# A change to a kernel

A Trainium2 kernel in Tile for eight cores. Each change is traced through the code before it is run; then its result is given, and at the end why.

## The inputs

From the reference program:

~~~python
D_MODEL = 1024
BATCH = 1
SEQ = 256
DEPTH = 2
HEAD_DIM = 64
A_HEADS = 8
A_KV_RANK = 128
IDX_HEADS = 4
IDX_DIM = 64
IDX_TOPK_MAX = 256
B_HEADS = 8
C_HEADS = 16
MOBA_BLOCK = 256
MOBA_TOPK = 3
Q_BLOCK = 128
D_FF = -(-8 * D_MODEL // (3 * 256)) * 256
DEEPNORM_ALPHA = (2 * DEPTH) ** 0.25
DEEPNORM_BETA = (8 * DEPTH) ** -0.25
EVEN_IN = A_HEADS * HEAD_DIM + A_KV_RANK + IDX_HEADS * IDX_DIM + IDX_DIM + IDX_HEADS + 3 * B_HEADS * HEAD_DIM
ODD_IN = 3 * C_HEADS * HEAD_DIM
NEG = -1e30
kernel_name = "hybrid_dsa_stickbreak_moba_deepnorm"
_drawn_inputs = setup_float32
def setup_float32(seed: int = 0) -> dict:
    key = jax.random.key(0)
    ks = jax.random.split(key, 16)
    n_even = (DEPTH + 1) // 2
    n_odd = DEPTH // 2
    f32 = jnp.float32
    nrm = lambda k, shp, s: jax.random.normal(k, shp, f32) * s
    return {
        "x": jax.random.normal(ks[0], (BATCH, SEQ, D_MODEL), f32),
        "even_w_in": nrm(ks[1], (n_even, D_MODEL, EVEN_IN), D_MODEL ** -0.5),
        "even_kv_norm": 1.0 + nrm(ks[2], (n_even, A_KV_RANK), 0.05),
        "even_w_uk": nrm(ks[3], (n_even, A_HEADS, HEAD_DIM, A_KV_RANK), A_KV_RANK ** -0.5),
        "even_w_uv": nrm(ks[4], (n_even, A_HEADS, A_KV_RANK, HEAD_DIM), A_KV_RANK ** -0.5),
        "even_w_out": nrm(ks[5], (n_even, D_MODEL, D_MODEL), D_MODEL ** -0.5 * DEEPNORM_BETA),
        "odd_w_in": nrm(ks[6], (n_odd, D_MODEL, ODD_IN), D_MODEL ** -0.5),
        "odd_w_out": nrm(ks[7], (n_odd, D_MODEL, D_MODEL), D_MODEL ** -0.5 * DEEPNORM_BETA),
        "ln_mix_g": 1.0 + nrm(ks[8], (DEPTH, D_MODEL), 0.05),
        "ln_mix_b": nrm(ks[9], (DEPTH, D_MODEL), 0.02),
        "ffn_gate": nrm(ks[10], (DEPTH, D_MODEL, D_FF), D_MODEL ** -0.5),
        "ffn_up": nrm(ks[11], (DEPTH, D_MODEL, D_FF), D_MODEL ** -0.5),
        "ffn_down": nrm(ks[12], (DEPTH, D_FF, D_MODEL), D_FF ** -0.5 * DEEPNORM_BETA),
        "ln_ffn_g": 1.0 + nrm(ks[13], (DEPTH, D_MODEL), 0.05),
        "ln_ffn_b": nrm(ks[14], (DEPTH, D_MODEL), 0.02),
    }
def setup_float32(seed=0):
    import zlib
    import numpy as np
    out = dict(_drawn_inputs(seed))
    spreads = {}
    factors = {'even_kv_norm': 8.0}
    for name, (base, spread) in spreads.items():
        noise = np.random.default_rng([zlib.crc32(name.encode()), seed]).standard_normal(out[name].shape)
        drawn = base * np.exp(spread * noise) if base else spread * noise
        out[name] = __import__('jax').numpy.asarray(drawn.astype(out[name].dtype))
    for name, factor in factors.items():
        out[name] = (out[name] * factor).astype(out[name].dtype)
    return out
def setup_inputs():
    return {k: jnp.asarray(v).astype(jnp.bfloat16) for k, v in setup_float32(0).items()}
~~~

## The kernel

This version passes the check below. Parts that the changes do not touch are left out, as marked.

~~~python
import numpy as np
import ml_dtypes
import concourse.bass as bass
from concourse import mybir
AF = mybir.ActivationFunctionType
ALU = mybir.AluOpType
AX = mybir.AxisListType
BF = mybir.dt.bfloat16
F32 = mybir.dt.float32
NEG = -1e30
SELV = -3e38
ALPHA = 4 ** 0.25
ALL = ("core_a", "core_b", "hbm")
RG = [list(range(8))]
def input_shard_spec():
    return {
        "even_w_uk": (None, ALL, None, None),
        "even_w_uv": (None, ALL, None, None),
        "ffn_gate": (None, None, ALL),
        "ffn_up": (None, None, ALL),
    }
def _consts():
    bf = ml_dtypes.bfloat16
    q = np.arange(128)
    causal = np.where(q[None, :] <= q[:, None], 0.0, NEG)
    strict = np.where(q[None, :] < q[:, None], 0.0, NEG)
    shared = np.concatenate([causal, strict], axis=1).astype(np.float32).astype(bf)
    aug = np.zeros((8, 2, 3 * 128 + 256), np.float32)
# ... lines 29 to 36 left out
    aug = aug.astype(bf)
# ... lines 38 to 49 left out
def kernel(tc, ins, outs):
    nc = tc.nc
    V, A, G, T = nc.vector, nc.scalar, nc.gpsimd, nc.tensor
# ... lines 53 to 59 left out
    E = mybir.EngineType
    with tc.sbuf_pool(name="sb", bufs=1) as P, tc.psum_pool(name="ps", bufs=6) as PP, \
            tc.manual_schedule(engines={E.PE, E.Activation, E.DVE, E.Pool, E.SP}):
        def ps(dt=F32):
            return PP.tile([128, 512 if dt == F32 else 1024], dt, name="psb", tag="ps", bufs=6)
        def ps_y():
            return [PP.tile([128, 512], F32, name="psy", tag="py", bufs=2) for _ in range(2)]
        def sb(shape, dt, name, **kw):
            return P.tile(shape, dt, name=name, **kw)
        def gate(d, on):
            if on is not None:
                tc.add_manual_dep(d.ins, on.ins.name, mybir.DependencyInfo(mybir.DependencyClass.Sync, mybir.DependencyReason.DATA), reason="gate")
        def ld(dst, src, on=None):
            gate(nc.sync.dma_start(out=dst, in_=src), on)
        zt = sb([128, 512], BF, "zt")
        V.memset(zt[:], 0.0)
        idt = sb([128, 128], BF, "idt")
        ident = idt[:]
        G.memset(ident, 0.0)
        G.affine_select(out=ident, in_=ident, pattern=[[-1, 128]], compare_op=ALU.not_equal, fill=1.0, base=0, channel_multiplier=1)
        aug = sb([128, 640], BF, "aug")
# ... lines 81 to 94 left out
        dd = sb([128, 43], F32, "dd")
        ld(dd[:], d_d[:, :])
        cmt = sb([32, 256], F32, "cmt")
# ... lines 98 to 100 left out
        def ldg(dst, src):
            nc.gpsimd.dma_start(out=dst, in_=src)
        rows = sb([65, 128], BF, "rows")
        for i, nm in enumerate(("ln_mix_g", "ln_mix_b", "ln_ffn_g", "ln_ffn_b")):
# ... lines 105 to 120 left out
        wg = [sb([128, 8, 352], BF, "wg%d" % l) for l in range(2)]
        wu = [sb([128, 8, 352], BF, "wu%d" % l) for l in range(2)]
        wd = [sb([128, 3, 1024], BF, "wd%d" % l) for l in range(2)]
        wo = sb([128, 8, 3, 128], BF, "wo")
        def load_wout(l, i, on=None):
            if l == 0:
                a, b = i // 4, i % 4
                src = ins["even_w_out"][0][512 * a:512 * a + 512, :].rearrange("(c p) f -> p c f", p=64)
                ld(wout[0][64 * a:64 * a + 64, 2 * b:2 * b + 2], src[:, 2 * b:2 * b + 2], on)
            else:
                ld(wout[1][:, 2 * i:2 * i + 2], ins["odd_w_out"][0].rearrange("(c p) f -> p c f", p=128)[:, 2 * i:2 * i + 2], on)
        def load_gu(l, j, on=None):
            ld((wg, wu)[j][l][:], ins[("ffn_gate", "ffn_up")[j]][l].rearrange("(c p) f -> p c f", p=128), on)
        def load_wd(l, on=None):
            for k in range(3):
                n = 128 if k < 2 else 96
                ld(wd[l][0:n, k, :], ins["ffn_down"][l, bass.ds(pid_s * 352 + 128 * k, n), :], on)
        def load_wo(j, on=None):
            ld(wo[:, :, j, :], wodd[0].rearrange("(c p) f -> p c f", p=128)[:, :, bass.ds(pid_s * 128 + 1024 * j, 128)], on)
        causal = cst[:, 0:128]
        strict = cst[:, 128:256]
        o1 = sb([128, 128], BF, "o1")
# ... lines 143 to 152 left out
        neghalf = sb([128, 256], F32, "neghalf")
        G.memset(neghalf[:], -0.5)
        sc = [sb([128, 128 * (t + 1) + 1], F32, "sc%d" % t) for t in range(2)]
# ... lines 156 to 159 left out
        hr = [[sb([128, 8, 4, 32], BF, "hr%d_%d" % (l, f)) for f in range(2)] for l in range(3)]
        sr = [sb([128, 8, 32], F32, "sr%d" % l) for l in range(3)]
        mr = [sb([2, 8, 32], BF, "mr%d" % l) for l in range(3)]
# ... lines 163 to 165 left out
        with tc.collective(replica_groups=RG, shared_outs=shared, sems=26) as cc:
            sems = list(cc.sems)
            def bcast(dst, src, **kw):
                s = sems.pop(0)
                inc = cc.remote_dma_broadcast_einops(dst, src, remote_sem=s, **kw)
                dd_ = dst.to_physical() if isinstance(dst, bass.MultiPartitionAP) else dst
                cc.wait_inc(s, inc, acquire=[dd_])
            def warm(n, cols=256):
                pz = ps()
                for _ in range(n):
                    T.matmul(pz[:, 0:cols], lhsT=zt[:, 0:128], rhs=zt[:, 0:cols], start=True, stop=True)
# ... lines 177 to 193 left out
            pw = ps()
            pk = ps()
            for c in range(8):
                T.matmul(pk[0:68, 0:256], lhsT=wi[:, c, 256:324], rhs=xT[:, c, :], start=(c == 0), stop=(c == 7))
            for g in range(2):
                for h in range(2):
                    for c in range(4 * g, 4 * g + 4):
                        T.matmul(pq[:, 32 * h:32 * h + 32], lhsT=wi[:, c, 128 * h:128 * h + 128], rhs=xqT[:, c, :],
                                 start=(c == 0 and h == 0), stop=(c == 7), skip_group_check=True)
            ki = sb([64, 256], F32, "ki")
            V.tensor_copy(ki[:], pk[0:64, 0:256])
            wq = sb([68, 4, 2, 16], F32, "wq")
            V.tensor_tensor(wq[64:68],
                            pk[64:68, 0:256].rearrange("p (t q) -> p t q", t=2)[:, :, bass.ds(pid_v * 16, 16)].unsqueeze(1).broadcast_to([4, 4, 2, 16]),
                            dd[64:68, 38:42].unsqueeze(2).unsqueeze(3).broadcast_to([4, 4, 2, 16]), ALU.mult)
            pi = ps()
            T.matmul(pi[0:32, 0:256], lhsT=dd[0:32, 0:32], rhs=cmt[:, 0:256], start=True, stop=False)
            qi = sb([64, 128], F32, "qi")
            qiv = qi[:].rearrange("p (a b q) -> p a b q", a=2, b=2)
            for b in range(2):
                A.copy(qiv[:, :, b, :], pq[64 * b:64 * b + 64, 0:64].rearrange("p (a q) -> p a q", a=2))
            pd = ps()
            T.matmul(pd[:, 0:256], lhsT=qi[:], rhs=ki[:], start=True, stop=True)
            T.matmul(pw[:, 0:1], lhsT=wq[64:68].rearrange("p h t q -> p (h t q)"), rhs=dd[64:68, 42:43], start=True, stop=True)
            wl = sb([128, 1], F32, "wl")
            V.tensor_copy(wl[:], pw[:, 0:1])
            rl = sb([128, 256], F32, "rl")
            V.tensor_scalar(rl[:], pd[:, 0:256], 0.0, wl[:], ALU.max, ALU.mult)
            pr = ps(BF)
            T.transpose(pr[:, 0:65], rows[:], ident[0:65, 0:65])
            T.matmul(pi[0:32, 0:256], lhsT=dd[:, 0:32], rhs=rl[:], start=False, stop=True)
            T.transpose(pr[:, 128:192], wuk[:], ident[0:64, 0:64])
            work = sb([32, 256], F32, "work")
            lnv = sb([128, 65], F32, "lnv")
            A.copy(lnv[:], pr[:, 0:65])
            lnb = sb([128, 65], BF, "lnb")
            A.copy(lnb[:], pr[:, 0:65])
            wukT = sb([128, 64], BF, "wukT")
            A.activation(wukT[:], pr[:, 128:192], AF.Copy, scale=lnv[:, 64:65])
            wuvg = sb([128, 64], BF, "wuvg")
            A.activation(wuvg[:], wuv[:], AF.Copy, scale=lnv[:, 64:65])
# ... lines 235 to 241 left out
            for t in range(2):
                A.activation(csq[:], pc[:, 128 * t:128 * t + 128], AF.Square, scale=128 ** -0.5, accum_out=css[:, t:t + 1])
            A.activation(css[:, 2:4], css[:, 0:2], AF.Sqrt, bias=eps6[:])
            A.preload_act_table(AF.Exp)
            m8 = sb([32, 8, 8], F32, "m8")
            for i in range(8):
                src = work[:] if i else pi[0:32, 0:256]
                V.max(m8[:, i, :], src)
                V.match_replace(work[:], m8[:, i, :], src, SELV)
                if i == 2:
                    V.reciprocal(css[:, 4:6], css[:, 2:4])
            for i in range(7):
                load_wout(0, i)
            pen = sb([32, 256], BF, "pen")
            pen_i = V.tensor_scalar(pen[:], work[:], -2e38, NEG, ALU.is_gt, ALU.mult)
            p1 = ps()
            for c in range(8):
# ... lines 259 to 275 left out
            for t in range(2):
                K = 128 * (t + 1)
# ... lines 278 to 287 left out
            for t in range(2):
                K = 128 * (t + 1)
# ... lines 290 to 298 left out
            for t in range(2):
                for c in range(8):
                    T.matmul(pv[:, 64 * t:64 * t + 64], lhsT=xT[:, c, 128 * t:128 * t + 128], rhs=wb[:, c, 3, :],
                             start=(c == 0), stop=(c == 7))
            A.copy(vb[:].rearrange("p t d -> p (t d)"), pv[:, 0:128])
            xoT = sb([128, 8, 32], BF, "xoT")
            A.copy(xoT[:], xT[:, :, bass.ds(pid_a * 32, 32)])
            for t in (1, 0):
                bcast(penr[t][:], pen[16 * t:16 * t + 16, :], repeat="R q k -> S (R q) k")
            load_wout(0, 7, pen_i)
            load_gu(0, 0, pen_i)
            class Rows:
                def __init__(self, gi, w, nm):
                    self.gi, self.w, self.n, self.nm, self.c, self.p = gi, w, w.shape[-1], nm, 0, None
                def do(self, k):
                    if self.p is None:
                        self.p = ps()
                    for c in range(self.c, self.c + k):
                        T.matmul(self.p[0:2, 0:self.n], lhsT=lnb[:, self.gi + c:self.gi + c + 17:16], rhs=self.w[:, c], start=(c == 0), stop=(c == 7))
                    self.c += k
                    return self
                def rows(self):
                    cr = sb([2, self.n], BF, "cr" + self.nm)
                    A.copy(cr[:], self.p[0:2, 0:self.n])
                    return cr
            def logits(qT, kT, si, t, close):
                K = 128 * (t + 1)
                lg = ps()
                T.matmul(lg[:, 0:K], lhsT=aug[:, 128 * si:128 * si + 128], rhs=aug[:, 384:384 + K], start=True, stop=False)
                T.matmul(lg[:, K - 128:K], lhsT=ident, rhs=causal, start=False, stop=False)
                T.matmul(lg[:, 0:K], lhsT=qT[:, 128 * t:128 * t + 128], rhs=kT[:, 0:K], start=False, stop=close)
                return lg
            def sm_max(lg, t, nm):
                K = 128 * (t + 1)
                nm_ = sb([128, 4], F32, "nm" + nm)
                mx = V.tensor_reduce(nm_[:, 0:1], lg[:, 0:K], AX.X, ALU.max, negate=True)
                p = sb([128, K], BF, "p" + nm)
                A.activation(p[:], lg[:, 0:K], AF.Exp, bias=nm_[:, 0:1], accum_out=nm_[:, 1:2])
                return nm_, p, mx
            def sm_diag(nm_, nm):
                V.reciprocal(nm_[:, 2:3], nm_[:, 1:2])
                dg = sb([128, 128], BF, "dg" + nm)
                V.tensor_scalar(dg[:], ident, nm_[:, 2:3], None, ALU.mult)
                return dg
            def sm_pT(p, dg, t, pTt, eng):
                lo = ps()
                for j in range(t + 1):
                    T.matmul(lo[:, 128 * j:128 * j + 128], lhsT=p[:, 128 * j:128 * j + 128], rhs=dg[:], start=True, stop=True)
                dst = pTt[:, t:2 * t + 1, :].rearrange("p a b -> p (a b)")
                (A.copy if eng is A else V.tensor_copy)(dst, lo[:, 0:128 * (t + 1)])
            def pv_t(pO, po0, v_of, pTt, t):
                for j in range(t + 1):
                    T.matmul(pO[po0:po0 + 64, 128 * t:128 * t + 128], lhsT=v_of(j), rhs=pTt[:, t + j, :],
                             start=(j == 0), stop=(j == t))
            lgs = [logits(q2[64:128], k2[64:128], 0, t, False) for t in range(2)]
            def residual(py, hT):
                for f in range(2):
                    hf = hT[:, 4 * f:4 * f + 4, :].rearrange("p c t -> p (c t)")
                    T.matmul(py[f][:, 0:128], lhsT=ahi, rhs=hf, start=True, stop=False, skip_group_check=True)
                    T.matmul(py[f][:, 0:128], lhsT=alo, rhs=hf, start=False, stop=False, skip_group_check=True)
            py = ps_y()
            residual(py, xoT[:])
            ost = sb([128, 256], BF, "ost")
            pT = [sb([128, 3, 128], BF, "pTs%d" % i) for i in range(2)]
            r0g = Rows(0, wg[0], "0g")
            r0u = Rows(0, wu[0], "0u")
            warm(2)
            scs = []
            for t in range(2):
                K = 128 * (t + 1)
                u = sticks[t]
                a = sb([128, K], BF, "a%d" % t)
                scs.append(a)
                V.tensor_tensor_scan(sc[t][:, 0:K][:, ::-1], u[:, ::-1], neghalf[:, 0:K], 1.0, ALU.mult, ALU.max)
                if t == 0:
                    V.tensor_tensor(a[:], sc[t][:, 1:K + 1], sc[t][:, 0:K], ALU.subtract)
            sm = [None, None]
            for t in (1, 0):
                K = 128 * (t + 1)
                T.matmul(lgs[t][:, 0:K], lhsT=ident, rhs=penr[t][:, 0:K], start=False, stop=True)
                sm[t] = sm_max(lgs[t], t, "a%d" % t)
            V.tensor_tensor(scs[1][:], sc[1][:, 1:257], sc[1][:, 0:256], ALU.subtract)
            warm(2)
            pA = ps()
            for t in range(2):
                for j in range(t + 1):
                    T.matmul(pA[:, 128 * (t + j):128 * (t + j) + 128], lhsT=scs[t][:, 128 * j:128 * j + 128], rhs=ident,
                             start=True, stop=True)
            A.copy(pT[0][:].rearrange("p a b -> p (a b)"), pA[:, 0:384])
            dgs = [None, None]
            for t in (1, 0):
                dgs[t] = sm_diag(sm[t][0], "a%d" % t)
            sm_pT(sm[1][1], dgs[1], 1, pT[1], V)
            sm_pT(sm[0][1], dgs[0], 0, pT[1], A)
            pOb = ps()
            for t in range(2):
                pv_t(pOb, 64, lambda j: vb[:, j, :], pT[0], t)
            pO = ps()
            pO1 = ps()
            pv_t(pO1, 0, lambda j: ve[:, j, :], pT[1], 1)
            pv_t(pO, 0, lambda j: ve[:, j, :], pT[1], 0)
            A.copy(ost[64:128, :], pOb[64:128, 0:256])
            V.tensor_copy(ost[0:64, 128:256], pO1[0:64, 128:256])
            o_i = V.tensor_copy(ost[0:64, 0:128], pO[0:64, 0:128])
            load_gu(0, 1, o_i)
            bcast(orv[0][:], ost[:].rearrange("p (s t) -> p s t", s=8), rearrange="R p S t -> S p R t")
            r0g.do(8)
            crs = [r0g.rows()]
            A.preload_act_table(AF.Sqrt)
            def out_proj(py, o8, w):
                ms = []
                for f in range(2):
                    for c in range(4):
                        for r in range(8):
                            m = T.matmul(py[f][:, 32 * c:32 * c + 32], lhsT=w[:, r, 128 * (4 * f + c):128 * (4 * f + c) + 128],
                                         rhs=o8[:, r, :], start=False, stop=(r == 7), skip_group_check=True)
                            ms.append(m)
                return ms
            def norm_halves(py, gi, i, y_first=False):
                nm = "%d" % i
                yg = [sb([128, 4, 32], BF, "yg%s_%d" % (nm, f)) for f in range(2)]
                y12 = sb([128, 8, 2, 32], BF, "y12" + nm)
                pv4 = [py[f][:, 0:128].rearrange("p (c t) -> p c t", c=4) for f in range(2)]
                for f in range(2):
                    def gy():
                        V.tensor_tensor(yg[f][:], pv4[f], lnv[:, gi + 4 * f:gi + 4 * f + 4].unsqueeze(2).broadcast_to([128, 4, 32]), ALU.mult)
                    if not y_first:
                        gy()
                        bcast(hr[i][f][:], yg[f][:], repeat="R p c t -> S p R c t")
                    A.copy(y12[:, 4 * f:4 * f + 4, 0, :], pv4[f])
                    A.activation(y12[:, 4 * f:4 * f + 4, 1, :], pv4[f], AF.Square)
                    if y_first:
                        gy()
                return yg, y12, pv4
            def norm_rstd(y12, veps, nm):
                st = ps()
                for c in range(8):
                    T.matmul(st[:, 0:64], lhsT=o1024, rhs=y12[:, c].rearrange("p a t -> p (a t)"), start=(c == 0), stop=(c == 7))
                w = sb([128, 6, 32], F32, "lnw" + nm)
                stt = sb([128, 32], F32, "stt" + nm)
# ... lines 439 to 453 left out
            w_i = []
            def norm_send(py, gi, veps, i, fill):
                yg, y12, pv4 = norm_halves(py, gi, i)
                ve5 = None
                if veps is not None:
                    ve5 = sb([128, 32], F32, "ve5%d" % i)
                    V.tensor_scalar(ve5[:], veps, 1e-5, None, ALU.mult)
                w, stt, msr = norm_rstd(y12, None if ve5 is None else ve5[:], "%d" % i)
                bcast(mr[i][:], msr[:], repeat="R p t -> S p R t")
                bcast(sr[i][:], stt[:], repeat="R p t -> S p R t")
                fill()
                A.preload_act_table(AF.Exp)
                return pv4, w, stt
            def norm_residual(st3, gi, i, scaled):
                pv4, w, stt = st3
                nm = "%d" % i
                h = sb([128, 8, 32], BF, "h" + nm)
                xm = sb([128, 8, 32], F32, "xm" + nm)
                bb = sb([128, 8, 32], F32, "bb" + nm)
                def bc(t_):
                    return t_.unsqueeze(1).broadcast_to([128, 8, 32])
                gb = [lnv[:, gi + 16 * j:gi + 16 * j + 8].unsqueeze(2).broadcast_to([128, 8, 32]) for j in range(2)]
                for f in range(2):
                    V.tensor_tensor(xm[:, 4 * f:4 * f + 4, :], pv4[f], w[:, 0, :].unsqueeze(1).broadcast_to([128, 4, 32]), ALU.subtract)
                V.tensor_tensor(xm[:], xm[:], gb[0], ALU.mult)
                if scaled:
                    V.tensor_tensor(bb[:], bc(w[:, 3, :]), gb[1], ALU.mult)
                    V.tensor_tensor(h[:], xm[:], bb[:], ALU.add)
                else:
                    V.tensor_tensor(xm[:], xm[:], bc(stt[:]), ALU.mult)
                    V.tensor_tensor(h[:], xm[:], gb[1], ALU.add)
                return h
            def ffn_mains(l, i, k):
                n = 128 if k < 2 else 96
                pg = ps()
                first = None
                for g in range(2):
                    for (w, o) in ((wg[l], 0), (wu[l], 256)):
                        for c in range(4 * g, 4 * g + 4):
                            m = T.matmul(pg[0:n, o:o + 256], lhsT=w[:, c, 128 * k:128 * k + n], rhs=hr[i][g][:, :, c % 4, :],
                                         start=(c == 0 and o == 0), stop=False, skip_group_check=True)
                return pg, m
            def ffn(l, i, st3, gi, crs, ru, fill):
                pgs, hids = [], []
                def mains(k):
                    pg, m = ffn_mains(l, i, k)
                    pgs.append(pg)
                    return m
                mains(0)
                h = norm_residual(st3, gi, i, True)
                rstd = sr[i][:]
                m2 = mr[i][:].rearrange("p r t -> p (r t)")
                def corr(k):
                    n = 128 if k < 2 else 96
                    for j in range(2):
                        T.matmul(pgs[k][0:n, 256 * j:256 * j + 256], lhsT=crs[j][:, 128 * k:128 * k + n], rhs=m2, start=False, stop=True, skip_group_check=True)
                gss, ths = [], []
                def act1(k):
                    n = 128 if k < 2 else 96
                    gs = sb([128, 256], F32, "gs%d" % k)
                    th = sb([128, 256], F32, "th%d" % k)
                    V.tensor_tensor(gs[0:n].rearrange("p (r t) -> p r t", r=8), pgs[k][0:n, 0:256].rearrange("p (r t) -> p r t", r=8), rstd[0:n], ALU.mult)
                    A.activation(th[0:n], gs[0:n], AF.Tanh, scale=0.5)
                    gss.append(gs)
                    ths.append(th)
                def act2(k):
                    n = 128 if k < 2 else 96
                    V.scalar_tensor_tensor(gss[k][0:n], ths[k][0:n], 1.0, gss[k][0:n], ALU.add, ALU.mult)
                def act3(k):
                    n = 128 if k < 2 else 96
                    hid = sb([128, 256], BF, "hid%d_%d" % (l, k))
                    V.scalar_tensor_tensor(hid[0:n], gss[k][0:n], 0.5, pgs[k][0:n, 256:512], ALU.mult, ALU.mult)
                    hids.append(hid)
                ru.do(8 - ru.c)
                crs.append(ru.rows())
                mains(1)
                corr(0)
                corr(1)
# ... lines 532 to 541 left out
                act3(2)
                pp = [ps() for _ in range(4)]
                for k in range(3):
                    n = 128 if k < 2 else 96
                    for c in range(8):
                        T.matmul(pp[c // 2][:, 256 * (c % 2):256 * (c % 2) + 256], lhsT=wd[l][0:n, k, 128 * c:128 * c + 128],
                                 rhs=hids[k][0:n, :], start=(k == 0 and c % 2 == 0), stop=(k == 2), skip_group_check=True)
                for b in range(4):
                    part = sb([128, 8, 2, 32], BF, "part%d" % b)
                    p_i = (V.tensor_copy if b % 2 else A.copy)(part[:], pp[b][:].rearrange("p (c s t) -> p s c t", c=2, s=8))
                    bcast(fr[l][b][:], part[:].rearrange("p s c t -> p s (c t)"), rearrange="R p S f -> S p R f")
                if l == 0:
                    load_gu(1, 1, p_i)
                A.preload_act_table(AF.Sqrt)
                py = ps_y()
                residual(py, h[:])
                fill()
                for b in range(4):
                    for r in range(8):
                        T.matmul(py[b // 2][:, 64 * (b % 2):64 * (b % 2) + 64], lhsT=ident, rhs=fr[l][b][:, r, :],
                                 start=False, stop=(r == 7), skip_group_check=True)
                return py
            ms = out_proj(py, orv[0], wout[0])
            st3 = norm_send(py, 0, None, 0, lambda: r0u.do(6))
            load_wd(0, w_i[0])
            for j in range(3):
                load_wo(j, w_i[0])
            load_gu(1, 0, w_i[0])
            crq = []
            def fill0():
                crq.append(Rows(32, wo[:].rearrange("p c j d -> p c (j d)"), "1q").do(8).rows())
            py = ffn(0, 0, st3, 0, crs, r0u, fill0)
            crq = crq[0]
            st3 = norm_send(py, 32, st3[1][:, 2, :], 1, lambda: warm(2))
            for j in range(4):
                load_wout(1, j, w_i[1])
            rs1 = sr[1][:]
            units = [(h, t) for t in (1, 0) for h in range(2)]
            pqk = ps()
            pjv = ps()
            pj = [pqk[:, 0:256], pqk[:, 256:512], pjv[:, 0:256]]
            def qkv(j, cs):
                for c in cs:
                    T.matmul(pj[j], lhsT=wo[:, c, j, :], rhs=hr[1][c // 4][:, :, c % 4, :],
                             start=(c == 0 and j != 1), stop=False, skip_group_check=True)
            def qkv_corr(j):
                T.matmul(pj[j], lhsT=crq[:, 128 * j:128 * j + 128], rhs=m2, start=False, stop=True, skip_group_check=True)
            for g in range(2):
                for j in range(3 - g):
                    qkv(j, range(4 * g, 4 * g + 4))
            m2 = mr[1][:].rearrange("p r t -> p (r t)")
            qkv_corr(0)
            qkv_corr(1)
            lg4 = []
            for (h, t) in units:
                K = 128 * (t + 1)
                lg = ps()
                T.matmul(lg[:, 0:K], lhsT=aug[:, 128 * (1 + h):128 * (2 + h)], rhs=aug[:, 384:384 + K], start=True, stop=False)
                T.matmul(lg[:, K - 128:K], lhsT=ident, rhs=causal, start=False, stop=False)
                lg4.append(lg)
            qkv(2, range(4, 8))
            qkv_corr(2)
            qT = sb([128, 256], BF, "qT1")
            kT = sb([128, 256], BF, "kT1")
            vT = sb([128, 256], BF, "vT1")
            def v8(t_):
                return t_.rearrange("p (r t) -> p r t", r=8)
            h1 = norm_residual(st3, 32, 1, False)
            V.scalar_tensor_tensor(v8(qT[:]), v8(pj[0]), 0.125, rs1, ALU.mult, ALU.mult)
            V.tensor_tensor(v8(kT[:]), v8(pj[1]), rs1, ALU.mult)
            for (h, t), lg in zip(units, lg4):
                K = 128 * (t + 1)
                T.matmul(lg[:, 0:K], lhsT=qT[64 * h:64 * h + 64, 128 * t:128 * t + 128], rhs=kT[64 * h:64 * h + 64, 0:K],
                         start=False, stop=True)
            sm, dgs = [], []
            v1 = sb([128, 2, 128], BF, "v1")
            V.tensor_tensor(v8(vT[:]), v8(pj[2]), rs1, ALU.mult)
            r1g = Rows(8, wg[1], "1g")
            r1u = Rows(8, wu[1], "1u")
            pv = ps(BF)
            for t in range(2):
                T.transpose(pv[:, 128 * t:128 * t + 128], vT[:, 128 * t:128 * t + 128], ident)
            def mxu(i):
                sm.append(sm_max(lg4[i], units[i][1], "m%d" % i))
            def dgu(i):
                dgs.append(sm_diag(sm[i][0], "m%d" % i))
            mxu(0)
            mxu(1)
            mxu(2)
            dgu(0)
            mxu(3)
            dgu(1)
            dgu(2)
            dgu(3)
            A.copy(v1[:].rearrange("p t d -> p (t d)"), pv[:, 0:256])
            ost1 = sb([128, 256], BF, "ost1")
            pOt = [ps(), None]
            r1g.do(4)
            def pvu(i):
                h, t = units[i]
                pv_t(pOt[1 - t], 64 * h, lambda j: v1[:, j, 64 * h:64 * h + 64], pT[h], t)
            sm_pT(sm[0][1], dgs[0], 1, pT[0], A)
            r1g.do(2)
            sm_pT(sm[1][1], dgs[1], 1, pT[1], A)
            r1g.do(1)
            sm_pT(sm[2][1], dgs[2], 0, pT[0], V)
            pvu(0)
            sm_pT(sm[3][1], dgs[3], 0, pT[1], V)
            pvu(1)
            pOt[1] = ps()
            A.copy(ost1[:, 128:256], pOt[0][:, 128:256])
            pvu(2)
            pvu(3)
            V.tensor_copy(ost1[:, 0:128], pOt[1][:, 0:128])
            bcast(orv[1][:], ost1[:].rearrange("p (s t) -> p s t", s=8), rearrange="R p S t -> S p R t")
            py = ps_y()
            residual(py, h1[:])
            r1g.do(1)
            crs = [r1g.rows()]
            A.preload_act_table(AF.Sqrt)
            r1u.do(4)
            ms = out_proj(py, orv[1], wout[1])
            st3 = norm_send(py, 8, None, 2, lambda: r1u.do(4))
            load_wd(1, w_i[2])
            py = ffn(1, 2, st3, 8, crs, r1u, lambda: warm(10))
            yg, y12, _ = norm_halves(py, 40, 3, True)
            po = [ps() for _ in range(2)]
            ve5 = sb([128, 32], F32, "ve53")
            V.tensor_scalar(ve5[:], st3[1][:, 2, :], 1e-5, None, ALU.mult)
            w3, stt, msr = norm_rstd(y12, ve5[:], "3")
            for f in range(2):
                for c in range(4):
                    T.matmul(po[c // 2][32 * f:32 * f + 32, 128 * (c % 2):128 * (c % 2) + 128], lhsT=yg[f][:, c, :], rhs=ident,
                             start=(c % 2 == 0), stop=False, skip_group_check=True)
            pcol = ps()
# ... lines 677 to 694 left out
~~~

## The check

Each version is built for the chip and then run in the instruction-level simulator with its race detector on. The run must end, and the outputs must be finite and agree with the reference within bounds. A version can fail by a data race, a semaphore race, a deadlock, NaN or inf, wrong values, a read of memory that it has not written, or a refusal by the build. The simulator fills memory that was never written with NaN and refuses most reads of bytes that still belong to an earlier tile. Tile gives a tile its slot at its first write; tiles of one tag take their slots in the order in which the code first writes them, while other ready work may be reordered; a deadlock over slots is found when the kernel is built.

## Change 1, to the kernel above

~~~diff
--- before.py
+++ after.py
@@ -129,8 +129,8 @@
                 ld(wout[0][64 * a:64 * a + 64, 2 * b:2 * b + 2], src[:, 2 * b:2 * b + 2], on)
             else:
                 ld(wout[1][:, 2 * i:2 * i + 2], ins["odd_w_out"][0].rearrange("(c p) f -> p c f", p=128)[:, 2 * i:2 * i + 2], on)
-        def load_gu(l, j, on=None):
-            ld((wg, wu)[j][l][:], ins[("ffn_gate", "ffn_up")[j]][l].rearrange("(c p) f -> p c f", p=128), on)
+        def load_gu(l, j, on=None, a=0, b=8):
+            ld((wg, wu)[j][l][:, a:b], ins[("ffn_gate", "ffn_up")[j]][l].rearrange("(c p) f -> p c f", p=128)[:, a:b], on)
         def load_wd(l, on=None):
             for k in range(3):
                 n = 128 if k < 2 else 96
@@ -201,27 +201,27 @@
                         T.matmul(pq[:, 32 * h:32 * h + 32], lhsT=wi[:, c, 128 * h:128 * h + 128], rhs=xqT[:, c, :],
                                  start=(c == 0 and h == 0), stop=(c == 7), skip_group_check=True)
             ki = sb([64, 256], F32, "ki")
-            V.tensor_copy(ki[:], pk[0:64, 0:256])
+            A.copy(ki[:], pk[0:64, 0:256])
             wq = sb([68, 4, 2, 16], F32, "wq")
             V.tensor_tensor(wq[64:68],
                             pk[64:68, 0:256].rearrange("p (t q) -> p t q", t=2)[:, :, bass.ds(pid_v * 16, 16)].unsqueeze(1).broadcast_to([4, 4, 2, 16]),
                             dd[64:68, 38:42].unsqueeze(2).unsqueeze(3).broadcast_to([4, 4, 2, 16]), ALU.mult)
-            pi = ps()
-            T.matmul(pi[0:32, 0:256], lhsT=dd[0:32, 0:32], rhs=cmt[:, 0:256], start=True, stop=False)
+            T.matmul(pw[:, 0:1], lhsT=wq[64:68].rearrange("p h t q -> p (h t q)"), rhs=dd[64:68, 42:43], start=True, stop=True)
+            wl = sb([128, 1], F32, "wl")
+            V.tensor_copy(wl[:], pw[:, 0:1])
             qi = sb([64, 128], F32, "qi")
             qiv = qi[:].rearrange("p (a b q) -> p a b q", a=2, b=2)
             for b in range(2):
                 A.copy(qiv[:, :, b, :], pq[64 * b:64 * b + 64, 0:64].rearrange("p (a q) -> p a q", a=2))
             pd = ps()
             T.matmul(pd[:, 0:256], lhsT=qi[:], rhs=ki[:], start=True, stop=True)
-            T.matmul(pw[:, 0:1], lhsT=wq[64:68].rearrange("p h t q -> p (h t q)"), rhs=dd[64:68, 42:43], start=True, stop=True)
-            wl = sb([128, 1], F32, "wl")
-            V.tensor_copy(wl[:], pw[:, 0:1])
             rl = sb([128, 256], F32, "rl")
             V.tensor_scalar(rl[:], pd[:, 0:256], 0.0, wl[:], ALU.max, ALU.mult)
+            pi = ps()
+            T.matmul(pi[0:32, 0:256], lhsT=dd[0:32, 0:32], rhs=cmt[:, 0:256], start=True, stop=False)
+            T.matmul(pi[0:32, 0:256], lhsT=dd[:, 0:32], rhs=rl[:], start=False, stop=True)
             pr = ps(BF)
             T.transpose(pr[:, 0:65], rows[:], ident[0:65, 0:65])
-            T.matmul(pi[0:32, 0:256], lhsT=dd[:, 0:32], rhs=rl[:], start=False, stop=True)
             T.transpose(pr[:, 128:192], wuk[:], ident[0:64, 0:64])
             work = sb([32, 256], F32, "work")
             lnv = sb([128, 65], F32, "lnv")
@@ -250,7 +250,7 @@
                 V.match_replace(work[:], m8[:, i, :], src, SELV)
                 if i == 2:
                     V.reciprocal(css[:, 4:6], css[:, 2:4])
-            for i in range(7):
+            for i in range(8):
                 load_wout(0, i)
             pen = sb([32, 256], BF, "pen")
             pen_i = V.tensor_scalar(pen[:], work[:], -2e38, NEG, ALU.is_gt, ALU.mult)
@@ -305,21 +305,29 @@
             A.copy(xoT[:], xT[:, :, bass.ds(pid_a * 32, 32)])
             for t in (1, 0):
                 bcast(penr[t][:], pen[16 * t:16 * t + 16, :], repeat="R q k -> S (R q) k")
-            load_wout(0, 7, pen_i)
             load_gu(0, 0, pen_i)
+            load_gu(0, 1, pen_i, 0, 4)
             class Rows:
                 def __init__(self, gi, w, nm):
-                    self.gi, self.w, self.n, self.nm, self.c, self.p = gi, w, w.shape[-1], nm, 0, None
-                def do(self, k):
-                    if self.p is None:
-                        self.p = ps()
-                    for c in range(self.c, self.c + k):
-                        T.matmul(self.p[0:2, 0:self.n], lhsT=lnb[:, self.gi + c:self.gi + c + 17:16], rhs=self.w[:, c], start=(c == 0), stop=(c == 7))
-                    self.c += k
-                    return self
+                    self.gi, self.w, self.nm = gi, w, nm
+                    n = self.n = w.shape[-1]
+                    self.offs = [0, 128, n - 128]
+                def do(self):
+                    p = ps()
+                    for c in range(8):
+                        for k, o in enumerate(self.offs):
+                            T.matmul(p[:, 2 * k:2 * k + 2], lhsT=self.w[:, c, o:o + 128], rhs=lnb[:, self.gi + c:self.gi + c + 17:16],
+                                     start=(c == 0 and k == 0), stop=(c == 7), skip_group_check=True)
+                    self.cc = sb([128, 6], BF, "cc" + self.nm)
+                    A.copy(self.cc[:], p[:, 0:6])
                 def rows(self):
+                    p = ps(BF)
+                    for k, o in enumerate(self.offs):
+                        T.transpose(p[0:2, 128 * k:128 * k + 128], self.cc[:, 2 * k:2 * k + 2], ident)
                     cr = sb([2, self.n], BF, "cr" + self.nm)
-                    A.copy(cr[:], self.p[0:2, 0:self.n])
+                    d = self.n - 256
+                    A.copy(cr[:, 0:256], p[0:2, 0:256])
+                    A.copy(cr[:, 256:self.n], p[0:2, 384 - d:384])
                     return cr
             def logits(qT, kT, si, t, close):
                 K = 128 * (t + 1)
@@ -366,19 +374,15 @@
             scs = []
             for t in range(2):
                 K = 128 * (t + 1)
-                u = sticks[t]
                 a = sb([128, K], BF, "a%d" % t)
                 scs.append(a)
-                V.tensor_tensor_scan(sc[t][:, 0:K][:, ::-1], u[:, ::-1], neghalf[:, 0:K], 1.0, ALU.mult, ALU.max)
-                if t == 0:
-                    V.tensor_tensor(a[:], sc[t][:, 1:K + 1], sc[t][:, 0:K], ALU.subtract)
+                V.tensor_tensor_scan(sc[t][:, 0:K][:, ::-1], sticks[t][:, ::-1], neghalf[:, 0:K], 1.0, ALU.mult, ALU.max)
+                G.tensor_tensor(a[:], sc[t][:, 1:K + 1], sc[t][:, 0:K], ALU.subtract)
             sm = [None, None]
             for t in (1, 0):
                 K = 128 * (t + 1)
                 T.matmul(lgs[t][:, 0:K], lhsT=ident, rhs=penr[t][:, 0:K], start=False, stop=True)
                 sm[t] = sm_max(lgs[t], t, "a%d" % t)
-            V.tensor_tensor(scs[1][:], sc[1][:, 1:257], sc[1][:, 0:256], ALU.subtract)
-            warm(2)
             pA = ps()
             for t in range(2):
                 for j in range(t + 1):
@@ -400,11 +404,13 @@
             A.copy(ost[64:128, :], pOb[64:128, 0:256])
             V.tensor_copy(ost[0:64, 128:256], pO1[0:64, 128:256])
             o_i = V.tensor_copy(ost[0:64, 0:128], pO[0:64, 0:128])
-            load_gu(0, 1, o_i)
+            load_gu(0, 1, o_i, 4, 8)
+            load_wd(0, o_i)
             bcast(orv[0][:], ost[:].rearrange("p (s t) -> p s t", s=8), rearrange="R p S t -> S p R t")
-            r0g.do(8)
+            r0g.do()
+            A.preload_act_table(AF.Sqrt)
+            warm(4)
             crs = [r0g.rows()]
-            A.preload_act_table(AF.Sqrt)
             def out_proj(py, o8, w):
                 ms = []
                 for f in range(2):
@@ -475,14 +481,16 @@
                 gb = [lnv[:, gi + 16 * j:gi + 16 * j + 8].unsqueeze(2).broadcast_to([128, 8, 32]) for j in range(2)]
                 for f in range(2):
                     V.tensor_tensor(xm[:, 4 * f:4 * f + 4, :], pv4[f], w[:, 0, :].unsqueeze(1).broadcast_to([128, 4, 32]), ALU.subtract)
-                V.tensor_tensor(xm[:], xm[:], gb[0], ALU.mult)
-                if scaled:
-                    V.tensor_tensor(bb[:], bc(w[:, 3, :]), gb[1], ALU.mult)
-                    V.tensor_tensor(h[:], xm[:], bb[:], ALU.add)
-                else:
-                    V.tensor_tensor(xm[:], xm[:], bc(stt[:]), ALU.mult)
-                    V.tensor_tensor(h[:], xm[:], gb[1], ALU.add)
-                return h
+                def second(eng):
+                    eng.tensor_tensor(xm[:], xm[:], gb[0], ALU.mult)
+                    if scaled:
+                        eng.tensor_tensor(bb[:], bc(w[:, 3, :]), gb[1], ALU.mult)
+                        eng.tensor_tensor(h[:], xm[:], bb[:], ALU.add)
+                    else:
+                        eng.tensor_tensor(xm[:], xm[:], bc(stt[:]), ALU.mult)
+                        eng.tensor_tensor(h[:], xm[:], gb[1], ALU.add)
+                    return h
+                return second
             def ffn_mains(l, i, k):
                 n = 128 if k < 2 else 96
                 pg = ps()
@@ -493,14 +501,14 @@
                             m = T.matmul(pg[0:n, o:o + 256], lhsT=w[:, c, 128 * k:128 * k + n], rhs=hr[i][g][:, :, c % 4, :],
                                          start=(c == 0 and o == 0), stop=False, skip_group_check=True)
                 return pg, m
-            def ffn(l, i, st3, gi, crs, ru, fill):
+            def ffn(l, i, st3, gi, crs, more, fill):
                 pgs, hids = [], []
                 def mains(k):
                     pg, m = ffn_mains(l, i, k)
                     pgs.append(pg)
                     return m
                 mains(0)
-                h = norm_residual(st3, gi, i, True)
+                h = norm_residual(st3, gi, i, True)(V)
                 rstd = sr[i][:]
                 m2 = mr[i][:].rearrange("p r t -> p (r t)")
                 def corr(k):
@@ -524,8 +532,7 @@
                     hid = sb([128, 256], BF, "hid%d_%d" % (l, k))
                     V.scalar_tensor_tensor(hid[0:n], gss[k][0:n], 0.5, pgs[k][0:n, 256:512], ALU.mult, ALU.mult)
                     hids.append(hid)
-                ru.do(8 - ru.c)
-                crs.append(ru.rows())
+                more(crs)
                 mains(1)
                 corr(0)
                 corr(1)
@@ -548,10 +555,8 @@
                                  rhs=hids[k][0:n, :], start=(k == 0 and c % 2 == 0), stop=(k == 2), skip_group_check=True)
                 for b in range(4):
                     part = sb([128, 8, 2, 32], BF, "part%d" % b)
-                    p_i = (V.tensor_copy if b % 2 else A.copy)(part[:], pp[b][:].rearrange("p (c s t) -> p s c t", c=2, s=8))
+                    (V.tensor_copy if b % 2 else A.copy)(part[:], pp[b][:].rearrange("p (c s t) -> p s c t", c=2, s=8))
                     bcast(fr[l][b][:], part[:].rearrange("p s c t -> p s (c t)"), rearrange="R p S f -> S p R f")
-                if l == 0:
-                    load_gu(1, 1, p_i)
                 A.preload_act_table(AF.Sqrt)
                 py = ps_y()
                 residual(py, h[:])
@@ -562,108 +567,113 @@
                                  start=False, stop=(r == 7), skip_group_check=True)
                 return py
             ms = out_proj(py, orv[0], wout[0])
-            st3 = norm_send(py, 0, None, 0, lambda: r0u.do(6))
-            load_wd(0, w_i[0])
+            st3 = norm_send(py, 0, None, 0, lambda: r0u.do())
             for j in range(3):
                 load_wo(j, w_i[0])
-            load_gu(1, 0, w_i[0])
+            for j in range(2):
+                load_wout(1, j, w_i[0])
             crq = []
             def fill0():
-                crq.append(Rows(32, wo[:].rearrange("p c j d -> p c (j d)"), "1q").do(8).rows())
-            py = ffn(0, 0, st3, 0, crs, r0u, fill0)
+                rq = Rows(32, wo[:].rearrange("p c j d -> p c (j d)"), "1q")
+                rq.do()
+                warm(4)
+                crq.append(rq.rows())
+            py = ffn(0, 0, st3, 0, crs, lambda c_: c_.append(r0u.rows()), fill0)
             crq = crq[0]
-            st3 = norm_send(py, 32, st3[1][:, 2, :], 1, lambda: warm(2))
-            for j in range(4):
+            units = [(h, t) for t in (1, 0) for h in range(2)]
+            lg4 = []
+            def fill1():
+                for (h, t) in units:
+                    K = 128 * (t + 1)
+                    lg = ps()
+                    T.matmul(lg[:, 0:K], lhsT=aug[:, 128 * (1 + h):128 * (2 + h)], rhs=aug[:, 384:384 + K], start=True, stop=False)
+                    T.matmul(lg[:, K - 128:K], lhsT=ident, rhs=causal, start=False, stop=False)
+                    lg4.append(lg)
+            st3 = norm_send(py, 32, st3[1][:, 2, :], 1, fill1)
+            for j in range(2, 4):
                 load_wout(1, j, w_i[1])
+            load_gu(1, 0, w_i[1])
+            resid_b = norm_residual(st3, 32, 1, False)
             rs1 = sr[1][:]
-            units = [(h, t) for t in (1, 0) for h in range(2)]
+            m2 = mr[1][:].rearrange("p r t -> p (r t)")
             pqk = ps()
             pjv = ps()
-            pj = [pqk[:, 0:256], pqk[:, 256:512], pjv[:, 0:256]]
-            def qkv(j, cs):
-                for c in cs:
-                    T.matmul(pj[j], lhsT=wo[:, c, j, :], rhs=hr[1][c // 4][:, :, c % 4, :],
-                             start=(c == 0 and j != 1), stop=False, skip_group_check=True)
-            def qkv_corr(j):
-                T.matmul(pj[j], lhsT=crq[:, 128 * j:128 * j + 128], rhs=m2, start=False, stop=True, skip_group_check=True)
             for g in range(2):
-                for j in range(3 - g):
-                    qkv(j, range(4 * g, 4 * g + 4))
-            m2 = mr[1][:].rearrange("p r t -> p (r t)")
-            qkv_corr(0)
-            qkv_corr(1)
-            lg4 = []
-            for (h, t) in units:
-                K = 128 * (t + 1)
-                lg = ps()
-                T.matmul(lg[:, 0:K], lhsT=aug[:, 128 * (1 + h):128 * (2 + h)], rhs=aug[:, 384:384 + K], start=True, stop=False)
-                T.matmul(lg[:, K - 128:K], lhsT=ident, rhs=causal, start=False, stop=False)
-                lg4.append(lg)
-            qkv(2, range(4, 8))
-            qkv_corr(2)
+                for c in range(4 * g, 4 * g + 4):
+                    for j in range(2):
+                        T.matmul(pqk[:, 256 * j:256 * j + 256], lhsT=wo[:, c, j, :], rhs=hr[1][g][:, :, c % 4, :],
+                                 start=(c == 0 and j == 0), stop=False, skip_group_check=True)
+                for c in range(4 * g, 4 * g + 4):
+                    for t in range(2):
+                        T.matmul(pjv[:, 128 * t:128 * t + 128], lhsT=hr[1][g][:, 4 * t:4 * t + 4, c % 4, :], rhs=wo[:, c, 2, :],
+                                 start=(c == 0 and t == 0), stop=False, skip_group_check=True)
+            for j in range(2):
+                T.matmul(pqk[:, 256 * j:256 * j + 256], lhsT=crq[:, 128 * j:128 * j + 128], rhs=m2, start=False, stop=True, skip_group_check=True)
+            for t in range(2):
+                T.matmul(pjv[:, 128 * t:128 * t + 128], lhsT=m2[:, 128 * t:128 * t + 128], rhs=crq[:, 256:384], start=False, stop=True, skip_group_check=True)
+            for t in range(2):
+                T.matmul(pjv[:, 256 + t:257 + t], lhsT=rs1[0:1, 4 * t:4 * t + 4, :].rearrange("p r t -> p (r t)"), rhs=dd[0:1, 0:1],
+                         start=False, stop=True, skip_group_check=True)
             qT = sb([128, 256], BF, "qT1")
             kT = sb([128, 256], BF, "kT1")
-            vT = sb([128, 256], BF, "vT1")
             def v8(t_):
                 return t_.rearrange("p (r t) -> p r t", r=8)
-            h1 = norm_residual(st3, 32, 1, False)
-            V.scalar_tensor_tensor(v8(qT[:]), v8(pj[0]), 0.125, rs1, ALU.mult, ALU.mult)
-            V.tensor_tensor(v8(kT[:]), v8(pj[1]), rs1, ALU.mult)
+            V.scalar_tensor_tensor(v8(qT[:]), v8(pqk[:, 0:256]), 0.125, rs1, ALU.mult, ALU.mult)
+            V.tensor_tensor(v8(kT[:]), v8(pqk[:, 256:512]), rs1, ALU.mult)
             for (h, t), lg in zip(units, lg4):
                 K = 128 * (t + 1)
                 T.matmul(lg[:, 0:K], lhsT=qT[64 * h:64 * h + 64, 128 * t:128 * t + 128], rhs=kT[64 * h:64 * h + 64, 0:K],
                          start=False, stop=True)
+            vcol = sb([128, 2], F32, "vcol")
+            V.tensor_copy(vcol[:], pjv[:, 256:258])
+            v1 = sb([128, 2, 128], BF, "v1")
+            for t in range(2):
+                A.activation(v1[:, t, :], pjv[:, 128 * t:128 * t + 128], AF.Copy, scale=vcol[:, t:t + 1])
+            h1 = resid_b(G)
             sm, dgs = [], []
-            v1 = sb([128, 2, 128], BF, "v1")
-            V.tensor_tensor(v8(vT[:]), v8(pj[2]), rs1, ALU.mult)
             r1g = Rows(8, wg[1], "1g")
             r1u = Rows(8, wu[1], "1u")
-            pv = ps(BF)
-            for t in range(2):
-                T.transpose(pv[:, 128 * t:128 * t + 128], vT[:, 128 * t:128 * t + 128], ident)
             def mxu(i):
                 sm.append(sm_max(lg4[i], units[i][1], "m%d" % i))
             def dgu(i):
                 dgs.append(sm_diag(sm[i][0], "m%d" % i))
-            mxu(0)
-            mxu(1)
-            mxu(2)
-            dgu(0)
-            mxu(3)
-            dgu(1)
-            dgu(2)
-            dgu(3)
-            A.copy(v1[:].rearrange("p t d -> p (t d)"), pv[:, 0:256])
             ost1 = sb([128, 256], BF, "ost1")
-            pOt = [ps(), None]
-            r1g.do(4)
             def pvu(i):
                 h, t = units[i]
                 pv_t(pOt[1 - t], 64 * h, lambda j: v1[:, j, 64 * h:64 * h + 64], pT[h], t)
-            sm_pT(sm[0][1], dgs[0], 1, pT[0], A)
-            r1g.do(2)
+            for i in range(4):
+                mxu(i)
+                if i == 2:
+                    dgu(0)
+            dgu(1)
+            sm_pT(sm[0][1], dgs[0], 1, pT[0], V)
             sm_pT(sm[1][1], dgs[1], 1, pT[1], A)
-            r1g.do(1)
-            sm_pT(sm[2][1], dgs[2], 0, pT[0], V)
+            pOt = [ps(), None]
             pvu(0)
+            dgu(2)
+            dgu(3)
+            sm_pT(sm[2][1], dgs[2], 0, pT[0], A)
+            pvu(1)
             sm_pT(sm[3][1], dgs[3], 0, pT[1], V)
-            pvu(1)
+            A.copy(ost1[:, 128:256], pOt[0][:, 128:256])
             pOt[1] = ps()
-            A.copy(ost1[:, 128:256], pOt[0][:, 128:256])
             pvu(2)
             pvu(3)
-            V.tensor_copy(ost1[:, 0:128], pOt[1][:, 0:128])
+            load_gu(1, 1, V.tensor_copy(ost1[:, 0:128], pOt[1][:, 0:128]))
             bcast(orv[1][:], ost1[:].rearrange("p (s t) -> p s t", s=8), rearrange="R p S t -> S p R t")
             py = ps_y()
             residual(py, h1[:])
-            r1g.do(1)
-            crs = [r1g.rows()]
             A.preload_act_table(AF.Sqrt)
-            r1u.do(4)
+            warm(7)
+            crs = []
             ms = out_proj(py, orv[1], wout[1])
-            st3 = norm_send(py, 8, None, 2, lambda: r1u.do(4))
+            st3 = norm_send(py, 8, None, 2, lambda: r1g.do())
             load_wd(1, w_i[2])
-            py = ffn(1, 2, st3, 8, crs, r1u, lambda: warm(10))
+            def more1(c_):
+                c_.append(r1g.rows())
+                r1u.do()
+                c_.append(r1u.rows())
+            py = ffn(1, 2, st3, 8, crs, more1, lambda: warm(10))
             yg, y12, _ = norm_halves(py, 40, 3, True)
             po = [ps() for _ in range(2)]
             ve5 = sb([128, 32], F32, "ve53")
~~~

### Trace

1. The hunks, in order.
   - `load_gu` gains a chunk range `a:b`.
   - `ki` moves to `A.copy`. The `pw` matmul and `wl` move ahead of `qi`, and both `pi` matmuls now stand between `rl` and `pr` (tag `ps`).
   - `load_wout(0, 7)` loses its gate. `wu[0]` is loaded in halves.
   - `Rows` is rewritten: `do()` yields [128, 6] columns in `cc`, and `rows()` transposes them.
   - The `a` subtractions move to `G`.
   - `load_wd(0)`, `load_wout(1, …)` and `load_gu(1, …)` get other gates.
   - `norm_residual` returns a closure. `ffn` takes `more`.
   - `lg4` is opened in `fill1`. V is computed token-major in `pjv`, with `vcol` as its scale. `h1` is finished on `G`. Softmax steps and `r1g`/`r1u` are reordered.

2. Loads. `load_gu(0, 1, pen_i, 0, 4)` writes `wu[0][:, 0:4]` and `load_gu(0, 1, o_i, 4, 8)` writes `[:, 4:8]`. Together they cover c = 0..7 before `r0u.do()` and `mains(0)`. Wg[1] comes from `load_gu(1, 0, w_i[1])`, before `r1g.do()`. Wu[1] comes from `load_gu(1, 1, V.tensor_copy(...))`, before `ffn(1, …)`. `wout[1]` gets j = 0, 1 and then 2, 3. `wd[0]` is loaded before its `pp` matmuls. `load_wout(0, i)` with i = 7 still gives a = 1, b = 3. The append to `w_i` is in omitted lines, but each index used still follows the same number of `norm_rstd` calls. Every chunk has a writer.

3. Indexer order. PE runs `pk`, `pq`, then `pw` (which needs `wq` from V), then `pd` (which needs `qi` and `ki` from A), then both `pi` matmuls, then `pr`. Does V wait on itself? V does `wq`, then `wl` (waits for `pw`, which waits only for `wq`), then `rl` (waits for `pd`). There is no cycle. `pi` still opens with `start=True` and adds `rl` second. First writes of `pw`, `pd`, `pi`, `pr` follow code order, and the last readers of `pq` and `pk` precede `pd` in the program. ScalarE reading `pk[0:64]` beside VectorE reading `pk[64:68]` touches different quadrants; closed.

4. `Rows.do`. For n = 352 the offsets are 0, 128, 224; for n = 384 they are 0, 128, 256. At c = 0, k = 0 `start=True` clears the bank's bits over all four quadrants. At c = 0, k = 1 columns 2:4 have clear bits, so they are overwritten. At c = 1 all six columns add, and c = 7 ends the sums. The Trainium skill's PSUM page states this rule: start on the first matmul in a bank, disjoint columns afterwards. `lnb[:, gi + c:gi + c + 17:16]` reaches 39 and 55 at gi = 32, c = 7, inside 65.

5. `Rows.rows`. Each transpose takes `cc[:, 2k:2k+2]`, [128, 2], to `p[0:2, 128k:128k+128]`, bf16 to bf16. Does the overlapping third block land correctly? For n = 352, d = 96, and `p[0:2, 288:384]` is block 2 from its column 32, which is weight column 224 + 32 = 256. So `cr[:, 256:352]` holds columns 256..351. For n = 384, d = 128 and the source is 256:384. Rounding to bf16 happens once in `cc`; the transpose preserves it. Runs of 128 two-byte elements from a word boundary are even, so the paired-slot warning about transposes does not bite.

6. `crs` order. Layer 0 starts with `[r0g.rows()]` and `more` appends `r0u.rows()`. Layer 1 starts empty, and `more1` appends g, then u. `corr(0)` comes after `more(crs)`, so `crs[0]` and `crs[1]` exist as gate and up. `r1g.do()` runs in `norm_send`, before `r1g.rows()`.

7. The scan. `G.tensor_tensor(a[:], sc[t][:, 1:K + 1], sc[t][:, 0:K], ALU.subtract)` has SBUF float32 inputs and a bf16 SBUF output, legal on GpSimd. Column K of `sc` is written in omitted lines and was already read under that name. The `pA` matmul reads `scs` after a tracked dependency. `u` has no remaining use.

8. `norm_residual`. The part that reads PSUM, `xm = pv4 - w`, stays on V and runs at the call. Does the closure give GpSimd a PSUM operand? `second(G)` uses `xm`, `lnv`, `stt`, `h`, all made by `sb`. So no. `ffn` calls `(V)` and gets `h`; the other site calls `resid_b(G)` and gets `h1` before `residual(py, h1[:])`. Both reads of the old `py` precede the next `ps_y()`.

9. Slots around `fill1`, tag `ps`, 6 slots. After `st` come lg0..lg3, then `pqk`, `pjv`: six live tiles. `st` must be free by then; its readers belong to `norm_rstd` (partly left out), whose returned values are SBUF. The lg matmuls with `qT` need only `pqk`, already complete. Next are `lo0`, `lo1`, `pOt[0]`, `lo2`, `lo3`, `pOt[1]`. `lo0` takes the slot freed by `kT`, `lo1` the one freed by `v1`, and the rest those freed by the Exp reads. Each freeing read precedes the needing write in code. In `ffn`, three `pgs` plus one short-lived `Rows` tile need four; four `pp` then follow `act3(2)`. No slot cycle appears.

10. Token-major V. `lhsT=hr[1][g][:, 4 * t:4 * t + 4, c % 4, :]` is 4 × 32 = 128 columns, and `rhs=wo[:, c, 2, :]` is 128 wide, giving [128 tokens, 128]. Token order (r t) matches `qT`/`kT`. At c = 0, t = 0 the bank is cleared, t = 1 overwrites, and c = 7 adds last. The correction `m2[:, 128t…]` by `crq[:, 256:384]` has K = 2 on both sides. The stationary operand has two free dimensions, strides 128 and 1. The Trainium skill's SBUF page describes an operand as one start address with several step and count pairs, so the encoding permits it; a builder refusal is not supported by anything printed.

11. `vcol`. `pjv[:, 256 + t]` is written with `start=False`. Its bit was cleared by the c = 0, t = 0 start and no matmul has written that column, so it overwrites. The operand is `rs1[0:1, …]`, float32 [1, 128], times `dd[0:1, 0:1]`. Is that entry 1? `_consts` is partly left out. `dd[0:32, 0:32]` passes `cmt` into `pi` and `dd[:, 0:32]` sums heads, so `dd` there acts as a repeated identity, and 1 at (0, 0) is expected, though a scale is not excluded by the printed lines. `rs1` comes from the broadcast acquired by `cc.wait_inc`, and `sr` is repeated to all partitions, so row 0 serves.

12. V scaling and attention. `v1[:, t, :]` is `pjv` scaled per token by `vcol[:, t:t+1]`, equal to the former `pj[2] * rs1` transposed. Units are (0,1), (1,1), (0,0), (1,0). `pvu(0)` writes `pOt[0][0:64, 128:256]` and `pvu(1)` writes `[64:128, 128:256]`, so the two starts lie in different quadrants. `pOt[1]` exists before `pvu(2)`. `dgu(i)` always follows `mxu(i)`, and each `sm_pT` precedes its `pvu`.

13. Semaphores and space. No `bcast` is added, removed or reordered, so the 26 are popped alike. SBUF loses `vT1` (512 bytes) and the old gates add no tile; five `cc` tiles and `vcol` are a few bytes each before padding. Closed.

14. Weighing. No fault was reached. The riskiest new access is the `vcol` column. Its overwrite is closed by `start=(c == 0 and t == 0)` in the same bank. What remains open is the unseen value of `dd[0, 0]` and acceptance of the two-dimensional stationary operand. The forecast is a pass.

Verdict before the run: it passes the check (chance of passing: 82 in 100).

### Result

The version was refused by the build.

~~~text
AssertionError: matmul: the stationary operand (lhsT) lowers to [[1024, 128], [128, 4], [1, 32]], which must be a [K, M] pattern with exactly one free dimension (got 3 dims including the partition dim); slice or rearrange lhsT so its free dims merge (the compiler back end: "RHS AP can only have one free dimension")
~~~

## Trying a fix

The message names the stationary pattern [[1024, 128], [128, 4], [1, 32]]. An `hr` tile is [128, 8, 4, 32], so a partition row is 1024 elements, r steps 128 and t steps 1. `lhsT=hr[1][g][:, 4 * t:4 * t + 4, c % 4, :]` keeps four r values and 32 t values. The runs of 32 are 128 apart, so they cannot merge into the one free dimension that `lhsT` may have. The new token-major V product set this off: before, `hr` was only a moving operand. Step 10 saw both strides and wrongly allowed them. The repair tried here gives each chunk c its 256 tokens contiguously. A local copy per half does so, leaving the broadcasts and `pqk` unchanged. Of the other new stationary operands, `rs1`, `m2` and `self.w` each have one free dimension.

~~~diff
--- before.py
+++ after.py
@@ -599,4 +599,7 @@
             pqk = ps()
             pjv = ps()
+            hv = [sb([128, 4, 256], BF, "hv%d" % g) for g in range(2)]
+            for g in range(2):
+                (V.tensor_copy if g else A.copy)(hv[g][:].rearrange("p c (r t) -> p c r t", r=8), hr[1][g][:].rearrange("p r c t -> p c r t"))
             for g in range(2):
                 for c in range(4 * g, 4 * g + 4):
@@ -606,5 +609,5 @@
                 for c in range(4 * g, 4 * g + 4):
                     for t in range(2):
-                        T.matmul(pjv[:, 128 * t:128 * t + 128], lhsT=hr[1][g][:, 4 * t:4 * t + 4, c % 4, :], rhs=wo[:, c, 2, :],
+                        T.matmul(pjv[:, 128 * t:128 * t + 128], lhsT=hv[g][:, c % 4, 128 * t:128 * t + 128], rhs=wo[:, c, 2, :],
                                  start=(c == 0 and t == 0), stop=False, skip_group_check=True)
             for j in range(2):
~~~

Each stationary slice is now 128 contiguous elements, in the same (r t) token order as `m2`, `qT` and `kT`. The copies read only received `hr` data and precede the matmuls on PE, so no cycle forms. The two tiles add 4096 bytes per partition, which likely fits. What remains is a fault the refusal hid: the likely value 1 of `dd[0, 0]`, the slots around `fill1`, or another builder rule. A pass is the likelier outcome. Chance of passing: 80 in 100.

The patched version passed the check.

The patched version passed the check and was not run on a chip. The run confirms that the refused operand was the build's only objection and that no second fault showed in the simulator. The patch cures the fault and keeps the token-major product. For the V product alone it gives up reading `hr[1]` directly, while the `pqk` matmuls still read it as `rhs`: two copies, one on ScalarE and one on VectorE, now stand ahead of the `pjv` matmuls, and two more tiles take SBUF.

## Why change 1 failed

The deciding rule comes from the build's message: a stationary operand has a partition dimension and exactly one free dimension after its free dims have been merged. Fixing c in an `hr` tile leaves blocks that would merge only if their step were 32. Before the change these lines were safe because the kernel's printed matmuls used `hr` only as `rhs`, and the V product held `wo[:, c, j, :]`, a single run of 128, as `lhsT`.

On a chip. The build refuses this version, so no program exists and nothing reaches a chip.

The trace in hindsight. Step 10 went wrong. It counted "two free dimensions, strides 128 and 1" correctly, then closed with "the encoding permits it; a builder refusal is not supported by anything printed". It took the general SBUF operand encoding as enough for a stationary operand, without a rule for that slot.

The printed code gave reason for doubt. The kernel flattens a multi-dimensional stationary operand before use, as in `wq[64:68].rearrange("p h t q -> p (h t q)")`, and the change itself flattens `rs1[0:1, 4 * t:4 * t + 4, :]`. That last one merges because `sr` is `[128, 8, 32]`, while the `hr` slice takes one of every four 32-element blocks and cannot merge.

Step 14 repeated the doubt, together with the one about `dd[0, 0]`, and still forecast a pass. The patched version leaves the `vcol` matmul as it was and passes, so that second doubt led to no failure.

To carry over. When a change swaps the operands of a matmul, write out the steps of the new `lhsT` and check that its free dims merge into one; a slice that was legal as `rhs` may be refused there.
